# A change to a kernel

A Trainium2 kernel in raw Bass. Each change is traced through the code before it is run; then its result is given, and at the end why.

## The inputs

From the reference program:

~~~python
D_MODEL = 1024
BATCH = 1
SEQ = 256
DEPTH = 2
N_META = 16
D_RNN = D_MODEL
LRU_HEADS = 16
LRU_HEAD_DIM = D_RNN // LRU_HEADS
CONV_A = 4
LRU_C = 8.0
D_CONV = D_MODEL
CONV_B = 3
N_GROUPS = 4
EXPERTS_PER_GROUP = 8
N_EXPERTS = N_GROUPS * EXPERTS_PER_GROUP
TOP_K = 2
D_EXPERT = D_MODEL // 2
BLK = 128
N_MIXERS = 2
N_A_LAYERS = (DEPTH + 1) // 2
N_B_LAYERS = DEPTH // 2
ALPHA = (2.0 * DEPTH) ** 0.25
BETA = (8.0 * DEPTH) ** -0.25
LN_EPS = 1e-5
SSM_GROUP = 16
N_GROUPS_2 = D_MODEL // SSM_GROUP
SSM_STATE = 64
DT_MIN = 1e-3
DT_MAX = 1e-1
N_HEADS = 8
QK_NOPE = 128
QK_ROPE = 64
V_HEAD = 128
Q_LORA = 384
KV_LORA = 256
ROPE_THETA = 10000.0
Q_BLOCK = 128
SM_SCALE = (QK_NOPE + QK_ROPE) ** -0.5
NEG_INF = -1e30
D_FF = 4 * D_MODEL
N_A_LAYERS_2 = DEPTH // 2
N_B_LAYERS_2 = DEPTH - N_A_LAYERS_2
DN_ALPHA = (2 * DEPTH) ** 0.25
DN_BETA = (8 * DEPTH) ** -0.25
RMS_EPS = 1e-6
_drawn_inputs = setup_inputs
def setup_inputs(seed=0):
    out = dict(first_inputs(seed))
    for name, value in second_inputs(seed + 1).items():
        if name != "x":
            out[name + "_2"] = value
    return out
def setup_inputs(seed=0):
    import zlib
    import numpy as np
    out = dict(_drawn_inputs(seed))
    spreads = {}
    factors = {'lru_conv_b': 3.752,
     'lru_b_a': 8.0,
     'lru_b_i': 8.0,
     'moe_b_group': 8.0,
     'moe_b_expert': 7.02,
     'ssm_lam_re_2': 64.0,
     'ssm_lam_im_2': 45.768,
     'ssm_log_dt_2': 46.848,
     'ssm_b_re_2': 63.936,
     'ssm_b_im_2': 64.0,
     'ssm_c_re_2': 64.0,
     'ssm_c_im_2': 64.0,
     'kv_norm_g_2': 8.0,
     'q_norm_g_2': 8.0}
    for name, (base, spread) in spreads.items():
        noise = np.random.default_rng([zlib.crc32(name.encode()), seed]).standard_normal(out[name].shape)
        drawn = base * np.exp(spread * noise) if base else spread * noise
        out[name] = __import__('jax').numpy.asarray(drawn.astype(out[name].dtype))
    for name, factor in factors.items():
        out[name] = (out[name] * factor).astype(out[name].dtype)
    return out
~~~

## The kernel

This version passes the check below. Parts that the changes do not touch are left out, as marked.

~~~python
from contextlib import ExitStack
import math
import numpy as np
import concourse.bass as bass
from concourse import mybir
F32 = mybir.dt.float32
I32 = mybir.dt.int32
U32 = mybir.dt.uint32
ALU = mybir.AluOpType
ACT = mybir.ActivationFunctionType
AX = mybir.AxisListType
P = 128
# ... lines 13 to 15 left out
SEQ = 256
T = NMETA + SEQ
# ... lines 18 to 39 left out
NCH = SEQ // CHUNK
# ... lines 41 to 47 left out
HEADS, NOPE, ROPE, VH = 8, 128, 64, 128
QL, KVL = 384, 256
SM_SCALE = (NOPE + ROPE) ** -0.5
# ... lines 51 to 59 left out
def first_and_second_block(nc, a, out):
    tab_dram = nc.dram_tensor("s5_tables", [3, P, SLOT], F32).ap()
    ctx = ExitStack()
    with ctx:
# ... lines 64 to 70 left out
        def share(kind, counts):
            total = 0
            for name, n in counts:
                shared[name], base[name] = kind, total
                total += n
        for kind in ("var", "sd", "normed"):
            share(kind, [(f"{n}_{kind}", len(b)) for n, b in ln_blocks.items()])
        for kind in ("turned", "hT"):
            share(kind, [(f"x_{kind}", 6)] + [(f"{n}_{kind}", 2 * len(b)) for n, b in ln_blocks.items()])
        share("mixed", [(f"{n}_mixed", len(b)) for n, b in ln_blocks.items() if n.startswith("mix")])
        share("piece", [(f"{n}_piece", 7 if n.startswith("mlp") else 1) for n in ln_blocks if not n.startswith("ffn")])
        share("products", [(f"{n}_products", 7) for n in ("s5", "mlp0", "mla", "mlp1")])
        share("sums", [(f"{n}_sums", k) for n, k in (("s5", 2), ("mlp0", 8), ("mla", 2), ("mlp1", 8))])
        for kind in ("gate_up", "silu", "hidT_ready", "down", "y_ready", "weights_in_slots", "combined"):
            share(kind, [(f"{kind}{l}", NE * (1 + (kind == "gate_up"))) for l in range(2)])
        share("one_hots", [(f"one_hots{l}", NGRP + 1) for l in range(2)])
        share("rows_picked", [(f"rows_picked{l}", NE) for l in range(2)])
        share("xT_ready", [(f"xT_ready{l}", NE + 1) for l in range(2)])
        for kind in ("logits", "choice", "ranks", "totals", "glog", "gexp", "vdiff", "vexp", "choices_ready",
                     "choices_turned", "choices_flat", "choices_spread", "spread_out", "rounds_known"):
            share(kind, [(f"{kind}{l}", 2 if kind in ("choice", "ranks") else 1) for l in range(2)])
        share("masked", [(f"masked{l}", 3 - l) for l in range(2)])
# ... lines 93 to 106 stand in the diff
        share("meta_by_dve", [("meta_sum", 1), ("meta_square", 1), ("meta_normed", 1)])
        share("left_normed", [(f"{n}_left", 1) for n in ("mix0", "ffn0", "mix1", "ffn1", "mlp1")])
        share("taken", [("ffn0_taken", 2), ("ffn1_taken", 2)])
        share("gated", [("lru_conv", 8), ("sc_joined", 12), ("s5_rotated", DC), ("glu_joined", GLU_UNITS)])
        share("projected", [("lru_proj", 16), ("sc_unit", 12), ("glu_proj", 8)])
        share("projected_2", [("lru_gated", 8), ("s5_bu", DC), ("scores", 2 * HEADS)])
        share("projected_3", [("s5_summed", DC), ("weighed", HEADS)])
        sems = {}
        def S(name):
            name = shared.get(name, name)
            if name not in sems:
                sems[name] = nc.alloc_semaphore(name)
            return sems[name]
        def nth(name, count):
            return S(name), base.get(name, 0) + count
# ... lines 122 to 128 left out
        ident = sb("ident", [P, P])
        ones = sb("ones", [P, P])
        before = sb("before", [P, P])
# ... lines 132 to 141 left out
        eps_t = sb("eps_t", [P, 3])
# ... lines 143 to 151 left out
        ps = ctx.enter_context(nc.psum_tensor("ps", [P, 8, 512], F32))
# ... lines 153 to 280 left out
        ff_s1, ff_s2, ff_s4 = (t.rearrange("p (k n) -> p k n", k=4) for t in (rowb[:, 0:512], rowb[:, 512:1024], tmp_a[:, 0:512]))
        ff_s3 = hT_b[1][:, 0:4]
# ... lines 283 to 440 left out
        ckv = region(9472, 2, KVL + ROPE)
        cq = region(10112, 2, QL)
        ckvT = region(10880, KVL // P, SEQ)
        cqT = region(11392, QL // P, SEQ)
        cos_t = region(12160, 2, ROPE // 2)
        sin_t = region(12224, 2, ROPE // 2)
        ang = region(12288, 2, ROPE // 2)
        angk = region(12352, 2, ROPE // 2)
# ... lines 449 to 473 left out
        def _(sp):
# ... lines 475 to 575 left out
            for h, signal in enumerate((nth("mlp1_left", 1), nth("mlp1_normed", 2))):
                sp.wait_ge(*signal)
                c = slice(512 * h, 512 * h + 512)
                sp.dma_start(out[0, P:SEQ, c], hres[:, 2, c]).then_inc(S("stored"), 16)
            sp.wait_ge(*nth("stored", 48))
        @block.gpsimd
        def _(pool):
            step = [0]
            def link(ins):
                step[0] += 1
                ins.then_inc(S("pool_step"), 1)
                pool.wait_ge(*nth("pool_step", step[0]))
# ... lines 588 to 631 left out
            def sc_differences(u):
# ... lines 633 to 639 left out
                elif u == 2:
                    pool.wait_ge(*nth("sc_tokens", 4))
# ... lines 642 to 662 left out
            def s5_by_sine(g):
                b = g % 2
                if g == 0:
                    pool.wait_ge(*nth("rot_ready", 3))
# ... lines 667 to 694 left out
        def _(pe):
# ... lines 696 to 823 left out
            def pick_rows(l, blocks, e):
                for i, b in enumerate(blocks):
                    m = BLOCKS[b][1]
                    for q in range(4):
                        mm = pe.matmul(ps[32 * q:32 * q + 32, 6, 0:2 * P], one_hot[0:m, i, CAP * (e % GROUP):CAP * (e % GROUP) + CAP],
                                       hres[0:m, b, 2 * P * q:2 * P * q + 2 * P], start=(i == 0), stop=(i == len(blocks) - 1),
                                       skip_group_check=True)
# ... lines 831 to 844 left out
            def s5_turns(n):
# ... lines 846 to 852 left out
                elif n <= 4:
                    i, c0 = (n - 1) // 2, 8 * ((n - 1) % 2)
                    if n == 1:
                        pe.wait_ge(*nth("s5_loaded", 16 * 7))
                        pe.wait_ge(*nth("b_kept", 1))
# ... lines 858 to 891 left out
            def moe(l):
# ... lines 893 to 937 left out
                def all_ranks():
# ... lines 939 to 941 left out
                    for j in range(nb):
                        mm = pe.matmul(ps[:, 7, P:P + 32], ones[:, :], o[:, 32 * j:32 * j + 32], start=(j == 0), stop=(j == nb - 1),
                                       skip_group_check=True)
# ... lines 945 to 963 left out
                def weigh_in(e):
# ... lines 965 to 967 left out
                    if l == 0 and e == NE - 1:
                        mm.then_inc(S("combined0"), 1)
                        combine_meta(y_out[e % 2], meta_w[e % 2], False).then_inc(S("meta_combined"), 1)
# ... lines 971 to 1079 left out
            pe.wait_ge(*nth("ident", 1))
# ... lines 1081 to 1182 left out
            for step, i in enumerate((5, 7)):
                pe.wait_ge(*nth("sc_tokens", step + 1))
                for u in range(2):
                    sc_product(u, i)
            pe.wait_ge(*nth("sc_tokens", 4))
# ... lines 1188 to 1206 left out
            def s5_inputs(i):
                pe.wait_ge(*nth("ffn1_hT", 2 * i + 2))
                for k in range(CHUNK):
                    for q in range(4):
                        r = slice(32 * q, 32 * q + 32)
                        mm = pe.matmul(ps[:, 4 * i + q, 0:SEQ].rearrange("p (m c) -> p m c", m=DC), pick_ch[r, k, :],
                                       hT[r, :, NMETA + NCH * k + 32 * i:NMETA + NCH * k + 32 * i + 32], start=(k == 0), stop=(k == CHUNK - 1),
                                       skip_group_check=True)
                mm.then_inc(S("s5_spread"), 1)
# ... lines 1216 to 1225 left out
            def s5_near(g):
                if g >= 3:
                    pe.wait_ge(*nth("s5_y", g - 2))
                for t in range(4):
                    s = 4 * g + t
                    for r in halves:
                        pe.matmul(ps[r, 2 + g % 3, 64 * t:64 * t + 64], t_map[r, s, :], s5_u[r, s, :],
                                  start=(t == 0), stop=False, skip_group_check=True)
            def s5_far(g):
# ... lines 1235 to 1237 left out
                for t in range(4):
                    s = 4 * g + t
                    for term, (i, q) in enumerate(((0, q1[:, 0]), (1, q1[:, 1]), (0, q2[:, 1]), (1, q2[:, 0]))):
                        for r in halves:
                            mm = pe.matmul(ps[r, 2 + g % 3, 64 * t + 1:64 * t + 64], w_map[r, s, i, :], q[r, t, 0:NCH - 1],
                                           start=False, stop=(term == 3), skip_group_check=True)
                mm.then_inc(S("s5_summed"), 1)
            def s5_back(h):
# ... lines 1246 to 1250 left out
                for k in range(CHUNK):
                    for q in range(4):
                        mm = pe.matmul(ps[32 * q:32 * q + 32, bank + k // 2, SEQ * (k % 2):SEQ * (k % 2) + SEQ].rearrange("p (m c) -> p m c", m=4),
                                       pick_back[:, k, :], lines[:, 4 * h:4 * h + 4, q, :], start=True, stop=True)
                mm.then_inc(S("s5_back"), 1)
# ... lines 1256 to 1261 left out
            pe.wait_ge(*nth("s5_u_act", 2))
# ... lines 1263 to 1266 left out
            for g in range(DC + 2):
# ... lines 1268 to 1275 left out
                if g == 6:
                    s5_back(0)
            s5_back(1)
            def glu_product(u, i):
                w, x = glu_factors(u, i)
                for k in range(4):
                    mm = pe.matmul(pair_part(u, i), w[:, k, :], x[:, k, :], start=(k == 0), stop=(k == 3), skip_group_check=True)
# ... lines 1283 to 1292 left out
            pe.wait_ge(*nth("glu_tokens", 1))
# ... lines 1294 to 1305 left out
            def pair_product(layer, j, i):
                w, x = first_factors(layer, j, i)
                for k in range(4):
                    mm = pe.matmul(pair_part(j, i), w[:, k, :], x[:, k, :], start=(k == 0), stop=(k == 3), skip_group_check=True)
                return mm
            def ff_first(layer, before_):
                transposes(before_, [1, 2], f"{before_}_normed", only=0)
                for j in range(4):
# ... lines 1314 to 1316 left out
                    for i in (1, 2):
                        if j == 0:
                            pe.wait_ge(*nth(f"{before_}_hT", i))
                        pair_product(layer, j, i)
                pe.wait_ge(*nth(f"{before_}_hT", 4))
                for j in range(4):
                    pe.wait_ge(*nth(f"ff_weights{layer}", j // 2 + 1))
# ... lines 1324 to 1330 stand in the diff
                    slot_wait(pe, f"ff1_{layer}_{j // 2}")
                    pe.wait_ge(*nth(f"ff_sq{layer}", j - 3))
                    for i in (1, 2):
                        pair_product(layer, j, i)
                    pe.wait_ge(*nth(f"ff_weights{layer}", j // 2 + 1))
                    for i in (6, 5, 7, 4, 3):
                        mm = pair_product(layer, j, i)
# ... lines 1338 to 1376 left out
                            transposes("mlp0", [1, 2], "mlp0_normed", only=1)
                        mm = pe.matmul(ps[:, bank + b, 0:n], hT[:, k, NMETA + P * b:NMETA + P * b + P], w[:, k, :],
                                       start=(k == 0), stop=(k == DC - 1))
                    mm.then_inc(S("latent"), 1)
# ... lines 1381 to 1397 stand in the diff
                    mm = pe.transpose(ps[:, 1, 256 * k + P * b:256 * k + P * b + P], cq[:, b, P * k:P * k + P], ident[:, :])
            for b in range(2):
                mm = pe.transpose(ps[:, 6, P * b:P * b + P], cq[:, b, 2 * P:3 * P], ident[:, :])
            mm.then_inc(S("cq_turned"), 1)
            for b in range(2):
                for hh in range(2):
                    bank = (7, 0, 1, 6)[2 * b + hh]
                    if (b, hh) == (0, 1):
                        pe.wait_ge(*nth("cqT", 1))
                    for k in range(2):
                        mm = pe.matmul(ps[:, bank, :].rearrange("p (h n) -> p h n", h=4), ckvT[:, k, P * b:P * b + P],
                                       wkv[:, k, 4 * hh:4 * hh + 4, NOPE:NOPE + VH], start=(k == 0), stop=(k == 1))
                    mm.then_inc(S("values"), 1)
            for b in range(2):
                bank = (7, 0)[b]
                pe.wait_ge(*nth("values_out", b + 1))
                for hh in range(2):
                    slot_wait(pe, f"q_b{hh}")
                    w = slot_view(f"q_b{hh}", 3, 768).rearrange("p k (h n) -> p k h n", h=4)
                    for k in range(3):
                        mm = pe.matmul(ps[:, bank, 256 * hh:256 * hh + 256].rearrange("p (h n) -> p h n", h=4),
                                       cqT[:, k, P * b:P * b + P], w[:, k, :, NOPE:NOPE + ROPE],
                                       start=(k == 0), stop=(k == 2), skip_group_check=True)
                mm.then_inc(S("q_rope"), 1)
            def rope_turned():
                for b in range(2):
                    pe.wait_ge(*nth("q_rotated", b + 1))
                    pe.wait_ge(*nth("values_out", 4))
                    for g in range(4):
                        mm = pe.transpose(ps[:, (1, 6)[b], P * g:P * g + P], qr_rot_b[b].rearrange("p h n -> p (h n)")[:, P * g:P * g + P],
                                          ident[:, :])
                    mm.then_inc(S("qr_turned"), 1)
                pe.wait_ge(*nth("k_rotated", 2))
                pe.wait_ge(*nth("q_rotated", 1))
                for b in range(2):
                    mm = pe.transpose(ps[:, 7, P * b:P * b + P], kr2[:, b].rearrange("p a n -> p (a n)"), ident[:, :])
                mm.then_inc(S("kr_turned"), 1)
            for h in range(HEADS):
                name = f"q_b{h // 4}"
                if h == HEADS - 2:
                    rope_turned()
                w = slot_view(name, 3, 768).rearrange("p k (h n) -> p k h n", h=4)
                if h % 2 == 0:
                    pe.wait_ge(*nth("keys_out", h // 2 + 1))
                for k in range(3):
                    mm = pe.matmul(ps[:, 2 + h // 2, SEQ * (h % 2):SEQ * (h % 2) + SEQ], w[:, k, h % 4, 0:NOPE], cqT[:, k, :],
# ... lines 1444 to 1450 stand in the diff
                    pe.wait_ge(*nth("score_max", u - 3))
                n = P * (b + 1)
                pe.matmul(ps[:, (2 + u % 4) % 4, 0:n], qnT[:, h, P * b:P * b + P], knT[:, h, 0:n], start=True, stop=False)
                pe.matmul(ps[:, (2 + u % 4) % 4, 0:n], qrT[:, h // 2, P * b:P * b + P], krT[h % 2][:, 0:n], start=False, stop=True)\
# ... lines 1455 to 1460 stand in the diff
                for c in range(b + 1):
                    mm = pe.transpose(ps[:, 4 + b, P * c:P * c + P], prob[u % 4][:, P * c:P * c + P], ident[:, :])
                mm.then_inc(S("prob_turned"), 1)
            def weigh(u):
# ... lines 1465 to 1468 left out
                for c in range(b + 1):
                    mm = pe.matmul(ps[:, 6 + h % 2, P * b:P * b + P], val[:, c, VH * h:VH * h + VH], probT[b][:, c, :],
                                   start=(c == 0), stop=(c == b), skip_group_check=True)
                if b == 1:
                    mm.then_inc(S("weighed"), 1)
            for u in range(2 * HEADS + 4):
                if u < 2 * HEADS:
                    scores(u)
                if 3 <= u < 2 * HEADS + 3:
# ... lines 1478 to 1483 left out
        def _(act):
            A = nc.scalar.activation
            step = [0]
            def link(ins):
                step[0] += 1
                ins.then_inc(S("act_step"), 1)
                act.wait_ge(*nth("act_step", step[0]))
            def meta_sd():
                act.wait_ge(*nth("meta_squared", 1))
                A(meta_acc[:, 2, :], ps[:, 5, 0:NTAIL], ACT.Sqrt, scale=1.0 / D, bias=eps_t[:, 0:1]).then_inc(S("meta_sd"), 1)
            def evac_turned(n, blocks, bank=0, only=None, between=None):
                for i, b in enumerate(blocks):
# ... lines 1496 to 1498 left out
                    for h in range(2):
# ... lines 1500 to 1503 left out
                        if n == "ffn1":
                            A(hT[:, 4 * h:4 * h + 4, NMETA:T].rearrange("p m (k c) -> p m k c", k=CHUNK)[:, :, :, 32 * i:32 * i + 32],
                              ps[:, bank + j % 2, :].rearrange("p (m c k) -> p m k c", m=4, k=CHUNK), ACT.Copy).then_inc(S(f"{n}_hT"), 1)
                            continue
                        A(hT[:, 4 * h:4 * h + 4, t0:t0 + m], ps[:, bank + j % 2, :].rearrange("p (c n) -> p c n", c=4)[:, :, 0:m],
                          ACT.Copy).then_inc(S(f"{n}_hT"), 1)
            def deviations(n, only=None):
                for i, b in enumerate(ln_blocks[n]):
# ... lines 1512 to 1515 left out
                    A(mean_var[0:m, i, 2:3], mean_var[0:m, i, 1:2], ACT.Sqrt, bias=eps_t[0:m, 0:1]).then_inc(S(f"{n}_sd"), 1)
            def s5_constants(e):
                if e == 8:
                    act.wait_ge(*nth("s5_loaded", 16 * 7))
                    A(raw_b[:, 2], raw_b[:, 0], ACT.Copy).then_inc(S("b_kept"), 1)
                    A(pre[0:SG, 2, 1:2], pre[0:SG, 2, 0:1], ACT.Exp).then_inc(S("p_dt"), 1)
                    act.wait_ge(*nth("p_half", 1))
                    A(pre[0:SG, 4, :], pre[0:SG, 3, :], ACT.Tanh).then_inc(S("p_tanh"), 1)
                    act.wait_ge(*nth("p_theta", 1))
                    A(pre[0:SG, 8, :], pre[0:SG, 7, :], ACT.Sin, scale=0.5).then_inc(S("p_sin"), 1)
                    A(pre[0:SG, 9, :], pre[0:SG, 7, :], ACT.Sin).then_inc(S("p_sin"), 1)
                    A(pre[0:SG, 10, :], pre[0:SG, 7, :], ACT.Abs).then_inc(S("p_sin"), 1)
                    act.wait_ge(*nth("p_sin", 3))
                    A(pre[0:SG, 10, :], pre[0:SG, 10, :], ACT.Sin, scale=-1.0, bias=eps_t[0:SG, 1:2]).then_inc(S("p_sin"), 1)
                for n in TURNS_AT.get(e, ()):
                    if 1 <= n <= 4:
                        act.wait_ge(*nth("prep_turned", n + 1))
                        A(b_turned[(n - 1) // 2][:, 8 * ((n - 1) % 2):8 * ((n - 1) % 2) + 8, :],
                          ps[:, 6, :].rearrange("p (c g) -> p c g", c=8), ACT.Copy).then_inc(S("prep_out"), 1)
                    if 7 <= n <= 8:
                        act.wait_ge(*nth("prep_turned", n + 1))
                        A(c_states[n - 7].rearrange("p s (e j) -> p s e j", e=2), ps[:, 6, :].rearrange("p (j s e) -> p s e j", j=8, e=2),
                          ACT.Copy, scale=(1.0, -1.0)[n - 7])\
                            .then_inc(S("prep_out"), 1)
                    if 12 <= n <= 14:
                        act.wait_ge(*nth("prep_turned", n + 1))
                        A(tab_t[:, :, SC * (14 - n):SC * (15 - n)], ps[:, 6, :].rearrange("p (s c) -> p s c", s=ST), ACT.Copy)\
                            .then_inc(S("prep_out"), 1)
                    if n >= 15:
# ... lines 1545 to 1547 left out
                        A(tab_b[:, 4 * (n - 15):4 * (n - 15) + 4], ps[:, 6, :].rearrange("p (s i n) -> p s i n", s=4, i=2), ACT.Copy)\
                            .then_inc(S("prep_out"), 1)
            def rotations(e):
                if e == 12:
                    act.wait_ge(*nth("rot_turns", 1))
                    A(s5_cos, s5_sines[:, 1], ACT.Abs).then_inc(S("rot_abs"), 1)
                    act.wait_ge(*nth("rot_abs", 1))
                    A(s5_cos, s5_cos, ACT.Sin, scale=-2 * PI_IN, bias=eps_t[:, 1:2]).then_inc(S("rot_ready"), 1)
                if e == 13:
                    A(s5_sines[:, 0], s5_sines[:, 1], ACT.Sin, scale=2 * PI_IN).then_inc(S("rot_ready"), 1)
                    act.wait_ge(*nth("rot_ready", 2))
                    A(s5_sines[:, 1], s5_sines[:, 1], ACT.Sin, scale=-2 * PI_IN).then_inc(S("rot_ready"), 1)
            def s5_inputs_out(i):
                u_of = s5_u.rearrange("p (m q) c -> p q m c", q=4)
                act.wait_ge(*nth("s5_spread", i + 1))
                A(u_of[:, 0:2, :, 32 * i:32 * i + 32], ps[:, 4 * i:4 * i + 2, 0:SEQ].rearrange("p q (m c) -> p q m c", m=DC), ACT.Copy)\
                    .then_inc(S("s5_u_act"), 1)
            def moe(l):
                blocks = moe_blocks[l]
                nb = len(blocks)
                nt = T if l == 0 else SEQ
                if l == 0:
                    act.wait_ge(*nth("meta_quads", 1))
                    for hf in range(2):
                        A(meta_quads[:, 512 * hf:512 * hf + 512], ps[:, 2 + hf, :], ACT.Copy).then_inc(S("quads_out"), 1)
# ... lines 1573 to 1583 left out
                for e in range(NE):
# ... lines 1585 to 1587 left out
                    if e == 0:
                        act.wait_ge(*nth(f"choices_turned{l}", 1))
                        A(flat[:, 0:nt], ps[0:4, 7, 0:nt], ACT.Copy).then_inc(S(f"choices_flat{l}"), 1)
                    if e == 1:
                        act.wait_ge(*nth(f"choices_spread{l}", 1))
                        A(spread[:, :, 0:nt], ps[:, 0:4, 0:nt], ACT.Copy).then_inc(S(f"spread_out{l}"), 1)
                    if l == 0 and e == META_AT:
                        act.wait_ge(*nth("meta_turned", 1))
                        A(meta_h[:, :, :], ps[:, 6, 0:DC * NMETA].rearrange("p (c t) -> p c t", c=DC), ACT.Copy).then_inc(S("meta_out"), 1)
# ... lines 1597 to 1601 left out
                with act.If(rounds > 1):
                    with act.Fori(1, rounds) as r:
                        with act.Fori(0, NE) as e:
                            n = (r - 1) * NE + e
                            act.wait_ge(*nth(f"more_dispatched{l}", n + 1))
                            A(xT[0], ps[:, 6, 0:DC * CAP].rearrange("p (c s) -> p c s", s=CAP), ACT.Copy)\
# ... lines 1608 to 1622 left out
            A(soft[:, 1, :], soft[:, 0, :], ACT.Exp, scale=-1.0).then_inc(S("lam_exp"), 1)
            def lru_gate_act(m):
                act.wait_ge(*nth("lru_gated", m + 1))
                A(lru_r[:, m, :], ps[:, m % 2, 0:T], ACT.Sigmoid, bias=par[:, m, 5:6]).then_inc(S("act_r"), 1)
                A(lru_i[:, m, :], ps[:, 6 + m % 2, 0:T], ACT.Sigmoid, bias=par[:, m, 6:7]).then_inc(S("lru_sig"), 1)
                act.wait_ge(*nth("act_r", m + 1))
                A(lru_r[:, m, :], lru_r[:, m, :], ACT.Tanh, scale=soft[:, 4, m:m + 1]).then_inc(S("lru_tanh"), 1)
            for j in range(DC):
                act.wait_ge(*nth("lru_proj", j + 1))
                A(lru_x[:, j, PAD_A:PAD_A + T], ps[:, 2 + j % 4, 0:T], ACT.Copy).then_inc(S("lru_evac"), 1)
# ... lines 1633 to 1636 left out
            for j in range(DC, 2 * DC):
                act.wait_ge(*nth("lru_proj", j + 1))
                A(lru_y[:, j - DC, :], ps[:, 2 + j % 4, 0:T], ACT.Copy if j < DC + 4 else ACT.Gelu_apprx_tanh)\
# ... lines 1640 to 1649 left out
            for u in range(SC_UNITS):
# ... lines 1651 to 1653 left out
                A(sc_p3[u % 2], sc_part(u, 3), ACT.Copy)
                A(sc_p1[u % 2], sc_part(u, 1), ACT.Copy).then_inc(S("sc_copied"), 1)
            moe(1)
            for g in range(DC + 1):
                if g < DC:
                    act.wait_ge(*nth("s5_summed", g + 1))
                    A(s5_yr[:, 4 * g:4 * g + 4, :], ps[:, 2 + g % 3, 0:SEQ].rearrange("p (t c) -> p t c", t=4), ACT.Copy).then_inc(S("s5_y"), 1)
                if g in (5, 8):
                    h = g // 8
                    act.wait_ge(*nth("s5_back", h + 1))
# ... lines 1664 to 1666 left out
            for u in range(GLU_UNITS):
# ... lines 1668 to 1670 left out
                A(glu_p1[u % 2], pair_part(u, 1), ACT.Copy).then_inc(S("glu_copied"), 1)
                if u % 2:
                    act.wait_ge(*nth("glu_joined", u + 1))
                    A(glu_gate[u // 2 % 2], glu_gate[u // 2 % 2], ACT.Sigmoid).then_inc(S("glu_sig"), 1)
            def mlp(layer, before_):
# ... lines 1676 to 1678 left out
                for j in range(NPAIR):
                    act.wait_ge(*nth(f"ff_pair{layer}", j + 1))
                    if j >= 4:
                        act.wait_ge(*nth(f"ff_sq{layer}", j - 3))
                    A(ff_p1[j % 4], pair_part(j, 1), ACT.Copy).then_inc(S(f"ff_copied{layer}"), 1)
            mlp(0, "s5")
# ... lines 1685 to 1695 stand in the diff
                    A(dst[:, b, :], ps[:, bank + b, 0:full], ACT.Copy).then_inc(S("latent_out"), 1)
                    A(val[:, 0, 0:n], ps[:, bank + b, 0:n], ACT.Square, accum_out=sq_sum[:, 2 * i + b:2 * i + b + 1])\
                        .then_inc(S("latent_sq"), 1)
                    act.wait_ge(*nth("latent_sq", 2 * b + i + 1))
# ... lines 1700 to 1707 stand in the diff
            act.wait_ge(*nth("cq_turned", 1))
            A(cqT[:, 0:2, :], ps[:, 1, :].rearrange("p (k n) -> p k n", k=2), ACT.Copy).then_inc(S("cqT_a"), 1)
            A(cqT[:, 2, :], ps[:, 6, 0:256], ACT.Copy).then_inc(S("cqT_a"), 1)
            act.wait_ge(*nth("cqT_a", 2))
            act.sem_inc(S("cqT"), 1)
            def qr_evac():
                for b in range(2):
                    act.wait_ge(*nth("qr_turned", b + 1))
                    A(qrT[:, :, P * b:P * b + P], ps[:, (1, 6)[b], :].rearrange("p (g n) -> p g n", g=4), ACT.Copy)\
                        .then_inc(S("queries_out"), 1)
                act.wait_ge(*nth("kr_turned", 1))
                act.wait_ge(*nth("kr_zeros", 1))
                for i in range(2):
                    r = slice(64 * i, 64 * i + 64)
                    A(krT[i][r], ps[r, 7, 0:SEQ], ACT.Copy).then_inc(S("queries_out"), 1)
            for j in range(4):
# ... lines 1724 to 1726 left out
                A(qnT[:, 2 * j:2 * j + 2, :], ps[:, 2 + j, :].rearrange("p (h n) -> p h n", h=2), ACT.Copy).then_inc(S("queries_out"), 1)
            act.wait_ge(*nth("queries_out", 8))
            act.sem_inc(S("attn_left"), 1)
            for u in range(2 * HEADS + 5):
                if 3 <= u < 2 * HEADS + 3:
                    v = u - 3
                    act.wait_ge(*nth("prob_turned", v + 1))
                    A(probT[v % 2][:, 0:v % 2 + 1, :], ps[:, 4 + v % 2, 0:P * (v % 2 + 1)].rearrange("p (c n) -> p c n", n=P),
                      ACT.Copy).then_inc(S("probT"), 1)
                if u >= 6 and u % 2 == 0:
                    h = (u - 6) // 2
                    act.wait_ge(*nth("weighed", h + 1))
                    A(oT[:, h, :], ps[:, 6 + h % 2, 0:SEQ], ACT.Copy).then_inc(S("oT"), 1)
                if u < 2 * HEADS:
                    n = P * (u % 2 + 1)
                    act.wait_ge(*nth("score_max", u + 1))
                    A(prob[u % 4][:, 0:n], prob[u % 4][:, 0:n], ACT.Exp, bias=sq_sum[:, 16 + u:17 + u], scale=1.0,
# ... lines 1744 to 1747 left out
        def _(dve):
            V = nc.vector
            step = [0]
            def link(ins):
                step[0] += 1
                ins.then_inc(S("dve_step"), 1)
                dve.wait_ge(*nth("dve_step", step[0]))
# ... lines 1755 to 1778 left out
            def piece_sums(n, j, ready):
                b11, b12, b21, b22 = (quarter_of(n, j, h, n0) for h in range(2) for n0 in range(2))
                a11, a12, a21, a22 = (tokens_of(n, j, h, b) for b in range(2) for h in range(2))
# ... lines 1782 to 1791 left out
                link(V.tensor_tensor(s1, a21, a22, ALU.add))
# ... lines 1793 to 1807 left out
            def piece_tokens(n, j, ready):
                a11, a12, a21, a22 = (tokens_of(n, j, h, b) for b in range(2) for h in range(2))
# ... lines 1810 to 1812 left out
                link(V.tensor_tensor(s1, a21, a22, ALU.add))
# ... lines 1814 to 2004 left out
            def prep_coef():
                dve.wait_ge(*nth("p_dt", 1))
# ... lines 2007 to 2014 left out
                dve.wait_ge(*nth("p_tanh", 1))
# ... lines 2016 to 2019 left out
                dve.wait_ge(*nth("p_sin", 4))
# ... lines 2021 to 2186 left out
            def moe(l):
# ... lines 2188 to 2251 left out
                def meta_rows():
                    x_ = meta_x.rearrange("p (q h) t -> p h q t", h=2)
                    tail = slice(NMETA - NTAIL, NMETA)
                    dve.wait_ge(*nth("meta_combined", 1))
# ... lines 2256 to 2311 left out
            ins.then_inc(S("ident"), 1)
# ... lines 2313 to 2330 left out
            dve.wait_ge(*nth("lam_exp", 1))
# ... lines 2332 to 2384 left out
            def sc_tokens():
                a11, a12, a22 = sc_tok[0][:, 0:4], sc_tok[0][:, 4:8], sc_tok[1][:, 4:8]
                dve.wait_ge(*nth("ffn0_hT", 4))
                V.tensor_tensor(sc_s1, sc_s3, a22, ALU.add).then_inc(S("sc_tokens"), 1)
                dve.wait_ge(*nth("sc_tokens", 1))
                V.tensor_tensor(sc_s3, a11, sc_s3, ALU.subtract).then_inc(S("sc_tokens"), 1)
                V.tensor_tensor(sc_s2, sc_s1, a11, ALU.subtract).then_inc(S("sc_tokens"), 1)
                dve.wait_ge(*nth("sc_tokens", 3))
                V.tensor_tensor(sc_s4, a12, sc_s2, ALU.subtract).then_inc(S("sc_tokens"), 1)
# ... lines 2394 to 2408 left out
            def sc_gates(j):
                dve.wait_ge(*nth("sc_joined", 3 * j + 2))
                link(V.tensor_tensor(sc_cv, sc_cv, sc_cg, ALU.mult))
                for c in range(2):
                    ins = V.tensor_scalar(sc_a[:, c], sc_cv[:, c, 0:SEQ], par[:, 2 * j + c, 8:9], None, ALU.mult)
                for k in range(1, CONV_B):
                    link(ins)
                    for c in range(2):
                        ins = V.scalar_tensor_tensor(out=sc_a[:, c], in0=sc_cv[:, c, k:k + SEQ], scalar=par[:, 2 * j + c, 8 + k:9 + k],
# ... lines 2418 to 2420 left out
            sc_tokens()
# ... lines 2422 to 2434 left out
            for i in range(2):
                dve.wait_ge(*nth("s5_spread", i + 1))
                V.tensor_copy(u_of[:, 2:4, :, 32 * i:32 * i + 32], ps[:, 4 * i + 2:4 * i + 4, 0:SEQ].rearrange("p q (m c) -> p q m c", m=DC))\
# ... lines 2438 to 2462 left out
            dve.wait_ge(*nth("rot_ready", 3))
# ... lines 2464 to 2468 left out
            def glu_tokens():
                a11, a12, a22 = glu_tok[0][:, 0:4], glu_tok[0][:, 4:8], glu_tok[1][:, 4:8]
                dve.wait_ge(*nth("s5_g", 2))
                link(V.tensor_tensor(glu_s1, glu_s3, a22, ALU.add))
                V.tensor_tensor(glu_s3, a11, glu_s3, ALU.subtract)
                link(V.tensor_tensor(glu_s2, glu_s1, a11, ALU.subtract))
                V.tensor_tensor(glu_s4, a12, glu_s2, ALU.subtract).then_inc(S("glu_tokens"), 1)
# ... lines 2476 to 2498 left out
            glu_tokens()
            glu_weights(3)
            for u in range(GLU_UNITS):
# ... lines 2502 to 2508 left out
                if u % 2:
                    j = u // 2
                    dve.wait_ge(*nth("glu_sig", j + 1))
# ... lines 2512 to 2553 left out
                link(V.tensor_tensor(t1, b12, b11, ALU.subtract))
                V.tensor_tensor(b12, b22, b12, ALU.subtract)
                link(V.tensor_tensor(t2, b22, t1, ALU.subtract))
                V.tensor_tensor(t4, b21, t2, ALU.subtract).then_inc(S(f"ff_weights{layer}"), 1)
# ... lines 2558 to 2564 stand in the diff
            def join(layer, j):
                two_ = lambda t: t.rearrange("p (a n) -> p a n", a=2)
                one = lambda t: t.unsqueeze(1).to_broadcast([P, 2, P])
                even, odd, u = ff[:, 2 * j, :], ff[:, 2 * j + 1, :], two_(ff_u)
                dve.wait_ge(*nth(f"ff_copied{layer}", j + 1))
# ... lines 2570 to 2600 left out
            for b in range(2):
                link(V.tensor_scalar(ang[:, b, :], inv_f, pos_f[:, b:b + 1], None, ALU.mult))
            link(V.tensor_scalar(angk, ang, 1.0 / TWO_PI, ROUNDER, ALU.mult, ALU.add))
            link(V.tensor_scalar(angk, angk, ROUNDER, None, ALU.subtract))
            for c in (PI2_A, PI2_B, PI2_C):
                link(V.scalar_tensor_tensor(out=ang, in0=angk, scalar=-c, in1=ang, op0=ALU.mult, op1=ALU.add))
            V.tensor_scalar(ang, ang, PI_IN, -PI_IN, ALU.min, ALU.max).then_inc(S("angles"), 1)
            def rotate(x, dst, nh, b):
                h = ROPE // 2
                c = cos_t[:, b:b + 1, :].to_broadcast([P, nh, h])
                s = sin_t[:, b:b + 1, :].to_broadcast([P, nh, h])
# ... lines 2612 to 2618 left out
            def latent_norm(i):
                x, n, g, sem_ = ((ckv, KVL, g_kv, "kv_normed"), (cq, QL, g_q, "q_normed"))[i]
                dve.wait_ge(*nth("latent_rms", i + 1))
                dve.wait_ge(*nth("latent_out", 3 + i))
                link(V.reciprocal(sq_sum[:, 8 + 2 * i:10 + 2 * i], sq_sum[:, 4 + 2 * i:6 + 2 * i]))
                for b in range(2):
# ... lines 2625 to 2635 stand in the diff
                V.tensor_copy(val[:, b, 512 * hh:512 * hh + 512], ps[:, (7, 0, 1, 6)[j], :]).then_inc(S("values_out"), 1)
            for b in range(2):
                dve.wait_ge(*nth("q_rope", b + 1))
                src = ps[:, (7, 0)[b], :].rearrange("p (h n) -> p h n", h=HEADS)
                rotate(src, qr_rot_b[b], HEADS, b).then_inc(S("q_rotated"), 1)
# ... lines 2641 to 2647 stand in the diff
                dve.wait_ge(*nth("scores", u + 1))
                if u >= 4:
                    dve.wait_ge(*nth("prob_turned", u - 3))
                x = prob[u % 4]
                sc = ps[:, (2 + u % 4) % 4, :]
# ... lines 2653 to 2665 left out
            for u in range(2 * HEADS + 2):
                if 2 <= u:
                    normalise(u - 2)
                if u < 2 * HEADS:
                    mask_and_max(u)
            dve.wait_ge(*nth("weighed", HEADS))
            piece_sums("mla", 0, ("oT", 4))
            piece_sums("mla", 1, ("oT", HEADS))
# ... lines 2674 to 2677 left out
def kernel(**inputs):
# ... lines 2679 to 2691 left out
    out = nc.dram_tensor("out_0", (1, SEQ, D), F32, kind="ExternalOutput").ap()
# ... lines 2693 to 2695 left out
~~~

## The check

Each version is built for the chip and then run in the instruction-level simulator with its race detector on. The run must end, and the outputs must be finite and agree with the reference within bounds. A version can fail by a data race, a semaphore race, a deadlock, NaN or inf, wrong values, a read of memory that it has not written, or a refusal by the build. The simulator fills memory that was never written with NaN and refuses most reads of bytes that still belong to an earlier tile. The race detector takes semaphore waits and drains, with what follows from them, as order. Queue order serves between TensorE's matmuls and transposes, except in the row-tile case below; on another engine it does not order a compute instruction's write after an earlier compute instruction's read, whatever the distance. It also counts as data races, when nothing orders them, two engines on one PSUM bank and 32-partition quadrant, reads included; two matmuls from different row tiles of one tiling mode into one bank and quadrant; and two Pool instructions in which different Q7 cores both read or both write the same 16 partitions, the cores being counted from each operand's start partition. A wait on an engine's compute instruction covers its earlier compute instructions. Most reads of SBUF or PSUM bytes last written under another tensor's name are refused, padding included.

## Change 1, to the kernel above

~~~diff
--- before.py
+++ after.py
@@ -93,14 +93,14 @@
         for kind in ("ff_pair", "ff_copied", "ff_sq"):
             share(kind, [(f"{kind}{l}", NPAIR) for l in range(2)])
         share("ff_weights", [("sc_weights", SC_UNITS - 1), ("glu_weights", GLU_UNITS)] + [(f"ff_weights{l}", 8) for l in range(2)])
-        share("ff_tokens", [("sc_tokens", 4), ("glu_tokens", 1)] + [(f"ff_tokens{l}", 1) for l in range(2)])
+        share("ff_tokens", [("sc_tokens", 4), ("glu_tokens", 1)] + [(f"ff_tokens{l}", 2) for l in range(2)])
         share("dve_constants", [("par_ready", 1), ("lam", 1), ("soft", 1), ("p_half", 1), ("p_theta", 1), ("s5_coef", 1),
                                 ("s5_x", 4), ("s5_same", 1), ("s5_shift", 1), ("s5_d", 1), ("maps_ready", 1),
                                 ("rot_turns", 1), ("sel_ready", 1), ("s5_u_dve", 2), ("angles", 1)])
         share("act_constants", [("lam_exp", 1), ("b_kept", 1), ("p_dt", 1), ("p_tanh", 1), ("p_sin", 4), ("rot_abs", 1), ("rot_ready", 3), ("s5_u_act", 2), ("glu_sig", 4), ("a_tab", 3),
-                                ("latent_rms", 2), ("ckvT", 1), ("cqT_a", 2), ("cqT", 1)])
+                                ("latent_rms", 2), ("ckvT", 2), ("cqT_a", 2), ("cqT", 1)])
         share("pe_constants", [("par_turned", 1), ("mix0_left_mixed", 1), ("first_picked0", 1), ("gate_half0", 1), ("prep_turned", 23),
-                               ("meta_combined", 1), ("mix1_left_mixed", 1), ("first_picked1", 1), ("gate_half1", 1), ("s5_spread", 2), ("s5_back", 2), ("ckv_turned", 1),
+                               ("meta_combined", 1), ("mix1_left_mixed", 1), ("first_picked1", 1), ("gate_half1", 1), ("s5_spread", 2), ("s5_back", 2), ("ckv_turned", 2),
                                ("cq_turned", 1), ("qr_turned", 2), ("kr_turned", 1)])
         share("evacuated", [("lru_evac", 16), ("sc_copied", 12), ("s5_g", 2), ("glu_copied", GLU_UNITS)])
         share("left_ready", [("lru_z", 8), ("sc_z", 8), ("s5_y", 8), ("glu_done", 8), ("oT", 8)])
@@ -1324,7 +1324,10 @@
                     pair_product(layer, j, 4)
                 pe.wait_ge(*nth(f"ff_tokens{layer}", 1))
                 for j in range(4):
-                    for i in (6, 5, 7, 3):
+                    pair_product(layer, j, 5)
+                pe.wait_ge(*nth(f"ff_tokens{layer}", 2))
+                for j in range(4):
+                    for i in (6, 7, 3):
                         mm = pair_product(layer, j, i)
                     mm.then_inc(S(f"ff_pair{layer}"), 1)
                 for j in range(4, NPAIR):
@@ -1381,17 +1384,18 @@
             pe.wait_ge(*nth("kv_normed", 2))
             for k in range(KVL // P):
                 for b in range(2):
-                    mm = pe.transpose(ps[:, 0, 256 * k + P * b:256 * k + P * b + P], ckv[:, b, P * k:P * k + P], ident[:, :])
-            mm.then_inc(S("ckv_turned"), 1)
-            pe.wait_ge(*nth("ckvT", 1))
+                    mm = pe.transpose(ps[:, k, P * b:P * b + P], ckv[:, b, P * k:P * k + P], ident[:, :])
+                mm.then_inc(S("ckv_turned"), 1)
             slot_wait(pe, "kv_b")
             wkv = slot_view("kv_b", 2, HEADS * (NOPE + VH)).rearrange("p k (h n) -> p k h n", h=HEADS)
-            for h in range(HEADS):
+            for pair_ in range(HEADS // 2):
                 for k in range(2):
-                    mm = pe.matmul(ps[:, 2 + h // 2, SEQ * (h % 2):SEQ * (h % 2) + SEQ], wkv[:, k, h, 0:NOPE], ckvT[:, k, :],
-                                   start=(k == 0), stop=(k == 1), skip_group_check=True)
-                if h % 2:
-                    mm.then_inc(S("keys"), 1)
+                    if pair_ == 0:
+                        pe.wait_ge(*nth("ckvT", k + 1))
+                    for h in (2 * pair_, 2 * pair_ + 1):
+                        mm = pe.matmul(ps[:, 2 + pair_, SEQ * (h % 2):SEQ * (h % 2) + SEQ], wkv[:, k, h, 0:NOPE], ckvT[:, k, :],
+                                       start=(k == 0 and h % 2 == 0), stop=(k == 1), skip_group_check=True)
+                mm.then_inc(S("keys"), 1)
             pe.wait_ge(*nth("q_normed", 2))
             for k in range(2):
                 for b in range(2):
@@ -1444,7 +1448,7 @@
                                    start=(k == 0), stop=(k == 2), skip_group_check=True)
                 if h % 2:
                     mm.then_inc(S("queries"), 1)
-            pe.wait_ge(*nth("attn_left", 1))
+            pe.wait_ge(*nth("queries_out", 7))
             def scores(u):
                 h, b = u // 2, u % 2
                 if u >= 4:
@@ -1455,6 +1459,8 @@
                     .then_inc(S("scores"), 1)
             def turn(u):
                 b = u % 2
+                if u == 0:
+                    pe.wait_ge(*nth("attn_left", 1))
                 pe.wait_ge(*nth("prob_normed", u + 1))
                 if u >= 2:
                     pe.wait_ge(*nth("probT", u - 1))
@@ -1685,11 +1691,6 @@
             for i in range(2):
                 deviations("mlp0", only=i)
                 evac_turned("mlp0", [1, 2], only=i)
-            act.wait_ge(*nth("angles", 1))
-            A(sin_t, ang, ACT.Sin).then_inc(S("a_tab"), 1)
-            A(angk, ang, ACT.Abs).then_inc(S("a_tab"), 1)
-            act.wait_ge(*nth("a_tab", 2))
-            A(cos_t, angk, ACT.Sin, scale=-1.0, bias=eps_t[:, 1:2]).then_inc(S("a_tab"), 1)
             for b in range(2):
                 for i, (bank, n, full, dst) in enumerate(((2, KVL, KVL + ROPE, ckv), (4, QL, QL, cq))):
                     act.wait_ge(*nth("latent", 2 * b + i + 1))
@@ -1700,8 +1701,14 @@
                     if b == 1:
                         A(sq_sum[:, 4 + 2 * i:6 + 2 * i], sq_sum[:, 2 * i:2 * i + 2], ACT.Sqrt, scale=1.0 / n, bias=eps_t[:, 2:3])\
                             .then_inc(S("latent_rms"), 1)
-            act.wait_ge(*nth("ckv_turned", 1))
-            A(ckvT, ps[:, 0, :].rearrange("p (k n) -> p k n", k=2), ACT.Copy).then_inc(S("ckvT"), 1)
+            for k in range(2):
+                act.wait_ge(*nth("ckv_turned", k + 1))
+                A(ckvT[:, k, :], ps[:, k, 0:SEQ], ACT.Copy).then_inc(S("ckvT"), 1)
+            act.wait_ge(*nth("angles", 1))
+            A(sin_t, ang, ACT.Sin).then_inc(S("a_tab"), 1)
+            A(angk, ang, ACT.Abs).then_inc(S("a_tab"), 1)
+            act.wait_ge(*nth("a_tab", 2))
+            A(cos_t, angk, ACT.Sin, scale=-1.0, bias=eps_t[:, 1:2]).then_inc(S("a_tab"), 1)
             for j in range(4):
                 act.wait_ge(*nth("keys", j + 1))
                 A(knT[:, 2 * j:2 * j + 2, :], ps[:, 2 + j, :].rearrange("p (h n) -> p h n", h=2), ACT.Copy).then_inc(S("keys_out"), 1)
@@ -2558,7 +2565,8 @@
             def first_tokens(layer, before_):
                 a11, a12, a22 = hT_b[0][:, 0:4], hT_b[0][:, 4:8], hT_b[1][:, 4:8]
                 dve.wait_ge(*nth(f"{before_}_hT", 4))
-                link(V.tensor_tensor(ff_s1, ff_s3, a22, ALU.add))
+                V.tensor_tensor(ff_s1, ff_s3, a22, ALU.add).then_inc(S(f"ff_tokens{layer}"), 1)
+                dve.wait_ge(*nth(f"ff_tokens{layer}", 1))
                 V.tensor_tensor(ff_s3, a11, ff_s3, ALU.subtract)
                 link(V.tensor_tensor(ff_s2, ff_s1, a11, ALU.subtract))
                 V.tensor_tensor(ff_s4, a12, ff_s2, ALU.subtract).then_inc(S(f"ff_tokens{layer}"), 1)
@@ -2625,11 +2633,11 @@
                     V.scalar_tensor_tensor(out=x[:, b, 0:n], in0=x[:, b, 0:n], scalar=sq_sum[:, 8 + 2 * i + b:9 + 2 * i + b],
                                            in1=g, op0=ALU.mult, op1=ALU.mult).then_inc(S(sem_), 1)
             latent_norm(0)
+            latent_norm(1)
             dve.wait_ge(*nth("a_tab", 3))
             for b in range(2):
                 link(rotate(ckv[:, b:b + 1, KVL:KVL + ROPE], kr2[:, b, 0:1, :], 1, b))
                 V.tensor_copy(kr2[:, b, 1, :], kr2[:, b, 0, :]).then_inc(S("k_rotated"), 1)
-            latent_norm(1)
             for j in range(4):
                 dve.wait_ge(*nth("values", j + 1))
                 b, hh = j // 2, j % 2
@@ -2641,7 +2649,7 @@
                 dve.wait_ge(*nth("q_rotated", b + 1))
             for j in range(2):
                 weights_ahead(j)
-            dve.wait_ge(*nth("attn_left", 1))
+            dve.wait_ge(*nth("qr_turned", 2))
             def mask_and_max(u):
                 b = u % 2
                 n = P * (b + 1)
~~~

### Trace

**Step 1. Hunks in order.**
- Shares: `ff_tokens{l}` goes from 1 to 2 counts, `ckvT` from 1 to 2, `ckv_turned` from 1 to 2. The other entries keep their places.
- PE `ff_first`: product 5 of pairs 0 to 3 is issued after `ff_tokens` 1; products 6, 7, 3 after `ff_tokens` 2.
- PE latent part: `ckv` transposes go to banks 0 and 1, with an increment per k; the key products run pair by pair, with waits on `ckvT` 1 and 2 and `start` only for the even head at k 0.
- PE: `attn_left` wait is replaced by `queries_out` 7, and moves into `turn(0)`.
- ACT: the three `a_tab` increments (`sin_t`, `angk`, `cos_t`) move from before the latent loop to after the `ckvT` copies; the `ckvT` copy is split in two.
- DVE `first_tokens`: the `ff_s1` add increments `ff_tokens` rather than using `link`.
- DVE: `latent_norm(1)` moves ahead of the `a_tab` wait and the k rotation.
- DVE: `attn_left` wait becomes `qr_turned` 2.

**Step 2. The ff_tokens counts.** Bases become sc_tokens 0, glu_tokens 4, ff_tokens0 5, ff_tokens1 7. DVE issues 4 increments in `sc_tokens`, 1 in `glu_tokens`, then in `first_tokens` one at `ff_s1` and one at `ff_s4`. For layer 0 these bring the semaphore to 6 and 7; PE waits for 5+1=6 and 5+2=7. For layer 1 they bring 8 and 9, waited for as 8 and 9. The counts match the order in which the code runs.

Does product 5 need only `ff_s1`? `first_factors` is left out. The short-convolution form `for step, i in enumerate((5, 7))` with `sc_tokens` step+1 pairs 5 with the first sum, which suggests it, but the ff table itself is unseen. The in-place `ff_s3` subtraction reads what the add also read; `dve.wait_ge(*nth(f"ff_tokens{layer}", 1))` orders the two. The weights for pairs 0 to 3 were waited on in the preceding product-4 loop. Each product remains a whole group of k 0 to 3, so no open accumulation group is split by the new order.

**Step 3. The shared act_constants semaphore.** `share` hands out bases in list order, and `nth` returns `S(name), base.get(name, 0) + count`. So one physical semaphore counts all these names, and a wait is only meaningful if increments come in list order. Do they still, with `a_tab` moved?

The list is: lam_exp 1, b_kept 1, p_dt 1, p_tanh 1, p_sin 4, rot_abs 1, rot_ready 3, s5_u_act 2, glu_sig 4, a_tab 3, latent_rms 2, ckvT 2, cqT_a 2, cqT 1.

Running totals: lam_exp base 0, b_kept 1, p_dt 2, p_tanh 3, p_sin 4, rot_abs 8, rot_ready 9, s5_u_act 12, glu_sig 14, a_tab 18, latent_rms 21, ckvT 23, cqT_a 25, cqT 27.

Before the latent loop every name through glu_sig has been raised, so the semaphore can stand at 18.

In the new ACT stream the next increments to it are the two `latent_rms` ones, in the b=1 trip. Loop by hand:
- b=0, i=0 and i=1: `latent_out` and `latent_sq` only; `if b == 1` is false.
- b=1, i=0: the Sqrt raises it to 19.
- b=1, i=1: the Sqrt raises it to 20.

Nothing between, since the sin and cos block is gone from its old place. In the old code that block had already taken it to 21, and the two Sqrts made 22 and 23.

**Step 4. Who waits on it.** DVE runs `latent_norm(0)`, whose first wait is `dve.wait_ge(*nth("latent_rms", i + 1))`, that is 21+1 = 22. The semaphore is at 20. What would bring the missing two?

ACT's next instructions are `act.wait_ge(*nth("ckv_turned", k + 1))` with k=0, and only after that the `ckvT` copy (to 21), then k=1 (to 22), then `a_tab`. So ACT must pass `ckv_turned` 1 first.

`ckv_turned` 1 is raised by PE after the k=0 transposes, and PE stands before them at `pe.wait_ge(*nth("kv_normed", 2))`. The `kv_normed` increments come from the scaling instructions of `latent_norm(0)`, which carry `.then_inc(S(sem_), 1)` and stand after the wait for 22.

The chain is closed: DVE waits for 22 from ACT, ACT waits for `ckv_turned` from PE, PE waits for `kv_normed` from DVE.

**Step 5. Could another increment lift the count?** Every name in the list that appears in the printed code is raised by ACT: the `A(...)` calls for lam_exp, b_kept, p_dt, p_tanh, p_sin, rot_abs, rot_ready, s5_u_act, glu_sig, a_tab, latent_rms, ckvT, cqT_a, and `act.sem_inc(S("cqT"), 1)`. Those before the latent loop fit within 18, as the old program's waits require. The later ones, `cqT_a` and `cqT`, are behind the blocked wait on the same queue. Some lines are left out, but the change does not touch them, and extra increments there would already have broken the counts of the old order. The three missing `a_tab` counts account for the gap: 19 and 20 instead of 22 and 23. The Trainium skill's big-picture page says that engines have their own instruction streams and synchronize only through semaphores, and its PSUM page that ScalarE's queue is strict FIFO, so nothing lets a later ACT instruction pass the blocked wait.

**Step 6. The latent keys and ckvT.** Were this point passed, would the rest hold? Transposes write banks 0 and 1, columns 0 to 255; ACT reads bank k after `ckv_turned` k+1. PE may write bank 1 at k=1 while ACT reads bank 0, which are different banks. For keys, pair 0 issues h=0 k=0 with `start` True, then h=1 k=0 with `start` False. The PSUM page states that such a first matmul clears the bits of the whole 2 KiB bank on its quadrants, so the h=1 columns 256 to 511 have clear bits and are overwritten; at k=1 both halves add. That is sound, and avoids h=1's start clearing h=0's bits while its group is open.

For `ckv_turned`, the pe_constants bases move by one for cq_turned and later names, in the order PE raises them. That list stays in order.

**Step 7. The attention waits.** `queries_out` 7 and `qr_turned` 2 lighten older waits. `queries_out` has 4 `qnT` increments, 2 from the `qrT` loop and 2 from the `krT` loop, 8 in all. Count 7 need not include the last copy, `krT[1]`, if `qr_evac` runs before the last `qnT` copy; where it is called is left out. If `qnT` for j=3 is last, 7 covers all `krT` copies. Either way this lies after the blocked point, and cannot be met first.

**Step 8. Weighing.** The stop in steps 3 to 5 depends on no timing: the semaphore holds 20 when DVE wants 22, and every supplier is behind a wait that leads back to DVE. The earlier new code, `ff_first` with the split token count, closes in its counts. Nothing printed before the latent norm points to an earlier failure. The forecast is that the run stops in the latent normalisation with ACT, PE and DVE waiting on each other.

Verdict before the run: it deadlocks (chance of passing: 3 in 100).

### Result

The version deadlocked.

~~~text
DeadlockException: Deadlock detected!
simulate(): machine quiescent with 25 timeline(s) still parked — deadlock:
  core 0 I-10602: parked on SemWait { wait: SyncWait { sync_type: semaphore, id: 121, ant_name: Some("pe_constants"), wait_mode: sem_ge_imm, wait_value: Some(36), wait_reg: None }, receive_overhead_ns: 8 }
  core 0 I-13772: parked on SemWait { wait: SyncWait { sync_type: semaphore, id: 155, ant_name: Some("act_constants"), wait_mode: sem_ge_imm, wait_value: Some(22), wait_reg: None }, receive_overhead_ns: 11 }
  core 0 I-649: parked on SemWait { wait: SyncWait { sync_type: semaphore, id: 139, ant_name: Some("values"), wait_mode: sem_ge_imm, wait_value: Some(4), wait_reg: None }, receive_overhead_ns: 0 }
  core 0 I-876: parked on SemWait { wait: SyncWait { sync_type: semaphore, id: 119, ant_name: Some("normed"), wait_mode: sem_ge_imm, wait_value: Some(15), wait_reg: None }, receive_overhead_ns: 8 }
[cut]
~~~

## Trying a fix

Steps 3 and 4 name this fault: `act_constants` parked at 22 is `latent_rms` 1 on base 21, and `pe_constants` at 36 is `ckv_turned` 1. The share list must follow the new order of ACT: `latent_rms`, `ckvT`, then `a_tab`.

~~~diff
--- before.py
+++ after.py
@@ -98,6 +98,6 @@
                                 ("s5_x", 4), ("s5_same", 1), ("s5_shift", 1), ("s5_d", 1), ("maps_ready", 1),
                                 ("rot_turns", 1), ("sel_ready", 1), ("s5_u_dve", 2), ("angles", 1)])
-        share("act_constants", [("lam_exp", 1), ("b_kept", 1), ("p_dt", 1), ("p_tanh", 1), ("p_sin", 4), ("rot_abs", 1), ("rot_ready", 3), ("s5_u_act", 2), ("glu_sig", 4), ("a_tab", 3),
-                                ("latent_rms", 2), ("ckvT", 2), ("cqT_a", 2), ("cqT", 1)])
+        share("act_constants", [("lam_exp", 1), ("b_kept", 1), ("p_dt", 1), ("p_tanh", 1), ("p_sin", 4), ("rot_abs", 1), ("rot_ready", 3), ("s5_u_act", 2), ("glu_sig", 4),
+                                ("latent_rms", 2), ("ckvT", 2), ("a_tab", 3), ("cqT_a", 2), ("cqT", 1)])
         share("pe_constants", [("par_turned", 1), ("mix0_left_mixed", 1), ("first_picked0", 1), ("gate_half0", 1), ("prep_turned", 23),
                                ("meta_combined", 1), ("mix1_left_mixed", 1), ("first_picked1", 1), ("gate_half1", 1), ("s5_spread", 2), ("s5_back", 2), ("ckv_turned", 2),
~~~

The bases become 18 for `latent_rms`, 20 for `ckvT`, 22 for `a_tab` and 25 for `cqT_a`, so each wait counts exactly the increments that ACT has issued by then. No total changes. The remaining risk is a fault hidden behind the deadlock, in the lighter waits on `queries_out` 7 and `qr_turned` 2; the last `qnT` copy is likely the eighth count, and `turn(0)` waits for it before heads 6 and 7 are scored. Chance of passing: 85 in 100.

The patched version passed the check.

The run confirms the reordered list; the patched version was not run on a chip. The patch cures the fault by moving the bases, adds no wait and gives up no part of the change. The other place to mend is the ACT stream, where the sin and cos block could go back ahead of the latent loop, at the price of that part. The forecast's "likely the eighth count" rests on left-out lines. No run tested the lighter waits alone.

## Why change 1 failed

The rule is that of `nth`: a wait becomes `base.get(name, 0) + count` on one shared semaphore, so the order of a list must be the order in which its names are raised. In the first kernel the sin and cos block stood before the latent loop, and its three increments kept `act_constants` in list order. The code's counts decide the case. A chip would hang too: the Trainium skill's page on debugging hangs lists unsatisfiable semaphore waits among the causes (not run).

The trace in hindsight. The forecast of the trace was right, by the true cause, and steps 3 and 4 decided it. Step 7 has one false sentence, off the deciding path: if `qr_evac` runs before the last `qnT` copy, count 7 on ACT's stream does include `krT[1]`, and what it leaves out is that `qnT` copy; `krT[1]` would be missed only if `qr_evac` ran after it. Step 2 took `ff_s1` for product 5 from the short convolution's pattern, with `first_factors` left out, and step 7 left the place of `qr_evac` open. The patched version keeps those lines and passes, so the simulator accepts them. It likewise accepts the new key-product order of step 6; on a chip these are not run.

To carry over. When increments move to another place in an engine's stream and several names share one counting semaphore through listed bases, recompute the bases and check that the list order is still the order in which the names are raised.
